# A change to a kernel

A Trainium2 kernel in Tile. Each change is traced through the code before it is run; then its result is given, and at the end why.

## The inputs

From the reference program:

~~~python
D_MODEL = 2048
BATCH = 1
SEQ = 256
DEPTH = 1
HGRN_WIDTH = D_MODEL // 2
HGRN_HEAD_DIM = 128
HGRN_HEADS = HGRN_WIDTH // HGRN_HEAD_DIM
HGRN_CHUNK = 64
ATTN_HEAD_DIM = 64
ATTN_HEADS = (D_MODEL // 2) // ATTN_HEAD_DIM
ATTN_KV_HEADS = 4
ATTN_WIDTH = ATTN_HEADS * ATTN_HEAD_DIM
KV_WIDTH = ATTN_KV_HEADS * ATTN_HEAD_DIM
WINDOW = 128
CONV_WIDTH = D_MODEL // 2
CONV_K = 3
N_BUCKETS = 32
MAX_DISTANCE = 128
ALPHA = (2.0 * DEPTH) ** 0.25
BETA = (8.0 * DEPTH) ** -0.25
LN_EPS = 1e-5
RMS_EPS = 1e-6
SPLIT_SIZES = (
    HGRN_WIDTH, HGRN_WIDTH, HGRN_WIDTH, HGRN_WIDTH,
    ATTN_WIDTH, KV_WIDTH, KV_WIDTH, ATTN_WIDTH,
    CONV_WIDTH, CONV_WIDTH, CONV_WIDTH, CONV_WIDTH,
    D_MODEL, D_MODEL, D_MODEL,
)
N_IN = sum(SPLIT_SIZES)
kernel_name = "hybrid_hgrn2_swa_sink_shortconv_gated_merge"
_first_inputs = setup_inputs
_narrow_inputs = setup_inputs
_drawn_inputs = setup_inputs
def setup_inputs(seed: int = 0) -> dict:
    key = jax.random.key(seed)
    ks = jax.random.split(key, 13)
    nrm = jax.random.normal
    f32 = jnp.float32
    return {
        "x": nrm(ks[0], (BATCH, SEQ, D_MODEL), f32),
        "w_in": nrm(ks[1], (DEPTH, D_MODEL, N_IN), f32) * D_MODEL ** -0.5,
        "w_proj_hgrn": nrm(ks[2], (DEPTH, HGRN_WIDTH, D_MODEL), f32) * (HGRN_WIDTH ** -0.5 * BETA),
        "w_proj_attn": nrm(ks[3], (DEPTH, ATTN_WIDTH, D_MODEL), f32) * (ATTN_WIDTH ** -0.5 * BETA),
        "w_proj_conv": nrm(ks[4], (DEPTH, CONV_WIDTH, D_MODEL), f32) * (CONV_WIDTH ** -0.5 * BETA),
        "w_out": nrm(ks[5], (DEPTH, D_MODEL, D_MODEL), f32) * (D_MODEL ** -0.5 * BETA),
        "lb_param": nrm(ks[6], (DEPTH, HGRN_WIDTH), f32) * 0.5,
        "hgrn_norm_g": 1.0 + 0.02 * nrm(ks[7], (DEPTH, HGRN_WIDTH), f32),
        "attn_sinks": nrm(ks[8], (DEPTH, ATTN_HEADS), f32),
        "conv_w": nrm(ks[9], (DEPTH, CONV_K, CONV_WIDTH), f32) * CONV_K ** -0.5,
        "rel_bias": nrm(ks[10], (N_BUCKETS, ATTN_HEADS), f32) * 0.1,
        "ln_g": 1.0 + 0.02 * nrm(ks[11], (DEPTH, D_MODEL), f32),
        "ln_b": 0.02 * nrm(ks[12], (DEPTH, D_MODEL), f32),
    }
def setup_inputs(seed=0):
    import zlib
    import numpy as np
    out = dict(_first_inputs(seed))
    spreads = {}
    factors = {'w_proj_attn': 2.895,
     'hgrn_norm_g': 8.0,
     'attn_sinks': 8.0,
     'rel_bias': 8.0,
     'ln_g': 2.91,
     'ln_b': 2.906}
    for name, (base, spread) in spreads.items():
        noise = np.random.default_rng([zlib.crc32(name.encode()), seed]).standard_normal(out[name].shape)
        drawn = base * np.exp(spread * noise) if base else spread * noise
        out[name] = __import__('jax').numpy.asarray(drawn.astype(out[name].dtype))
    for name, factor in factors.items():
        out[name] = (out[name] * factor).astype(out[name].dtype)
    return out
def setup_inputs(seed=0):
    out = dict(_narrow_inputs(seed))
    wider = {'hgrn_norm_g': 5.31, 'attn_sinks': 3.42, 'ln_g': 3.27, 'ln_b': 3.27}
    for name, times in wider.items():
        mean = out[name].mean()
        out[name] = (mean + times * (out[name] - mean)).astype(out[name].dtype)
    return out
def setup_inputs(seed=0):
    import zlib
    import numpy as np
    out = dict(_drawn_inputs(seed))
    spreads = {}
    factors = {}
    for name, (base, spread) in spreads.items():
        noise = np.random.default_rng([zlib.crc32(name.encode()), seed]).standard_normal(out[name].shape)
        drawn = base * np.exp(spread * noise) if base else spread * noise
        out[name] = __import__('jax').numpy.asarray(drawn.astype(out[name].dtype))
    for name, factor in factors.items():
        out[name] = (out[name] * factor).astype(out[name].dtype)
    return out
~~~

## The kernel

This version passes the check below.

~~~python
import math
from contextlib import ExitStack
import numpy as np
import concourse.bass as bass
import concourse.tile as tile
from concourse import mybir
from concourse.masks import make_identity
F32 = mybir.dt.float32
F32R = mybir.dt.float32r
U8 = mybir.dt.uint8
AF = mybir.ActivationFunctionType
ALU = mybir.AluOpType
AX = mybir.AxisListType
P = 128
T = 256
D = 2048
KT = D // P
NC = 512
HW = 1024
HD = 128
AH = 16
DH = 64
KVH = 4
ALPHA = 2.0 ** 0.25
LN_EPS = 1e-5
RMS_EPS = 1e-6
NEG = -3.0e38
LEVELS = (4, 8, 16)
EYE, NEAR, FAR, MASKS = 0, {1: 128, 2: 192}, 320, 512
BIG = 2.0 ** 64
LN_BIG = 64.0 * math.log(2.0)
HALF = 1024
W2 = 8
WARM = 2
POOL = 512
AI, AG = 0, 2
AQ, AFG, BQ, BG, BK, BV = 0, 4, 8, 12, 16, 17
CB, CC, CX, CG = 18, 22, 26, 30
MA, MB, MC = 34, 42, 50
def hybrid_kernel(ctx, tc, a, out):
    nc = tc.nc
    PSUM = bass.MemoryType.PSUM
    const = ctx.enter_context(tc.tile_pool(name="const", bufs=1))
    rawp = ctx.enter_context(tc.tile_pool(name="rawp", bufs=3))
    hip = ctx.enter_context(tc.tile_pool(name="hip", bufs=4))
    lop = ctx.enter_context(tc.tile_pool(name="lop", bufs=4))
    w8 = ctx.enter_context(tc.tile_pool(name="w8", bufs=12))
    w4 = ctx.enter_context(tc.tile_pool(name="w4", bufs=7))
    sm = ctx.enter_context(tc.tile_pool(name="sm", bufs=4))
    drp = ctx.enter_context(tc.tile_pool(name="drp", bufs=1, space=bass.MemoryType.DRAM))
    accp = ctx.enter_context(tc.tile_pool(name="accp", bufs=4, space=PSUM))
    bgp = ctx.enter_context(tc.tile_pool(name="bgp", bufs=4, space=PSUM))
    def t8(shape, name, dt=F32):
        return w8.tile(shape, dt, tag="w8", name=name)
    def t4(shape, name, dt=F32):
        return w4.tile(shape, dt, tag="w4", name=name)
    def t2(shape, name, dt=F32):
        return w4.tile(shape, dt, tag="w2", name=name, bufs=W2)
    def bank(name):
        return bgp.tile([P, NC], F32, tag="bg", name=name)
    def f32(ap):
        return ap.bitcast(F32)
    xs = [t8([P, 4, 2, T], f"xs{i}", F32R) for i in range(4)]
    def split_to(dst, src):
        nc.scalar.copy(out=dst[:, :, 0], in_=src)
        nc.vector.tensor_sub(out=dst[:, :, 1], in0=src, in1=f32(dst[:, :, 0]))
    def load_x(k0, n):
        xr = t4([P, n, T], f"xr{k0}")
        nc.sync.dma_start(out=xr, in_=a["xT"][:, k0 : k0 + n])
        return xs[k0 // 4][:, k0 % 4 : k0 % 4 + n], xr
    tasks = []
    def pump(n=1):
        while n and tasks:
            try:
                next(tasks[0])
                n -= 1
            except StopIteration:
                tasks.pop(0)
    def load_granule(src):
        raw = rawp.tile([P, 2, HALF], F32, tag="raw", name="raw")
        nc.sync.dma_start(out=raw, in_=src.rearrange("p (s n) -> p s n", s=2))
        return raw
    def split_w(r, hi=None, lo=None):
        hi = hi if hi is not None else hip.tile([P, HALF], F32R, tag="hi", name="hi")
        lo = lo if lo is not None else lop.tile([P, HALF], F32R, tag="lo", name="lo")
        nc.scalar.copy(out=hi, in_=r)
        nc.vector.tensor_sub(out=lo, in0=r, in1=f32(hi))
        return hi, lo
    def first_granule(src, k0, pieces):
        raw = rawp.tile([P, 2 * HALF], F32, tag="raw", name="raw")
        loaded = []
        at = 0
        for n in pieces:
            x = load_x(k0 + at, n)
            c = slice(at * NC, (at + n) * NC)
            nc.sync.dma_start(out=raw[:, c], in_=src[:, c])
            loaded.append((x, c))
            at += n
        halves = []
        for x, c in loaded:
            split_to(*x)
            if c.start % HALF == 0:
                halves.append((hip.tile([P, HALF], F32R, tag="hi", name="hi"), lop.tile([P, HALF], F32R, tag="lo", name="lo")))
            w = slice(c.start % HALF, c.start % HALF + c.stop - c.start)
            split_w(raw[:, c], *[y[:, w] for y in halves[-1]])
        return halves
    def accumulators():
        return [accp.tile([P, NC], F32, tag="acc", name="acc") for _ in range(2)]
    def rows(acc, xk, hi, lo, ts, first, last):
        nc.tensor.matmul(out=acc, lhsT=xk[:, 0, ts], rhs=hi, start=first, stop=False)
        nc.tensor.matmul(out=acc, lhsT=xk[:, 1, ts], rhs=hi, start=False, stop=False)
        nc.tensor.matmul(out=acc, lhsT=xk[:, 0, ts], rhs=lo, start=False, stop=last)
    def columns(acc, xk, hi, lo, first, last):
        if not first:
            nc.tensor.matmul(out=acc[:, :T], lhsT=lo, rhs=xk[:, 0], start=False, stop=False)
        nc.tensor.matmul(out=acc, lhsT=hi, rhs=xk, start=first, stop=last)
        if first:
            nc.tensor.matmul(out=acc[:, :T], lhsT=lo, rhs=xk[:, 0], start=False, stop=False)
    def gemm(src, xs, n, major, first=None):
        acc = accumulators()
        per = HALF // n
        kt = src.shape[0] * 2 * per
        k = 0
        for g in range(src.shape[0]):
            if first:
                halves = first_granule(src[g], k, first[g])
            else:
                raw = load_granule(src[g])
            for s in range(2):
                hi, lo = halves[s] if first else split_w(raw[:, s])
                for j in range(per):
                    xk = xs[k // 4][:, k % 4]
                    for b in range(2):
                        c = slice(b * P, b * P + P)
                        if major == "rows":
                            w = slice(j * n, j * n + n)
                            rows(acc[b][:, :n], xk, hi[:, w], lo[:, w], c, k == 0, k == kt - 1)
                        else:
                            w = slice(j * n + b * P, j * n + b * P + P)
                            columns(acc[b], xk, hi[:, w], lo[:, w], k == 0, k == kt - 1)
                    k += 1
                pump()
        return acc
    def rows512(c, first=None):
        return gemm(a["w_rows"][c], xs, NC, "rows", first)
    def columns256(c):
        return gemm(a["w_cols"][c], xs, T, "columns")
    def total(out, acc, p=slice(0, P)):
        rest = sm.tile([P, T], F32, name="rest", bufs=3)
        nc.scalar.copy(out=rest[p], in_=acc[p, T:])
        nc.vector.tensor_add(out=out, in0=acc[p, :T], in1=rest[p])
    def swish(out, x, scale=1.0):
        nc.scalar.activation(out=out, in_=x, func=AF.Sigmoid)
        nc.vector.scalar_tensor_tensor(out=out, in0=x, scalar=scale, in1=out, op0=ALU.mult, op1=ALU.mult)
    def constants():
        c = {}
        c["ident"] = const.tile([P, P], F32, name="ident")
        make_identity(nc, c["ident"])
        one = t2([P, P], "one")
        nc.vector.memset(one, 1.0)
        c["ones"] = const.tile([P, P], F32R, name="ones")
        nc.vector.tensor_copy(out=c["ones"], in_=one)
        c["mhalf"] = const.tile([P, 8], F32, name="mhalf")
        nc.vector.memset(c["mhalf"], -0.5)
        c["lnw"] = const.tile([P, 1], F32, name="lneps")
        nc.vector.memset(c["lnw"], LN_EPS)
        c["mask"] = const.tile([P, MASKS], U8, name="mask")
        mask = t4([P, MASKS], "maskf")
        nc.sync.dma_start(out=mask, in_=a["mask"])
        nc.vector.tensor_copy(out=c["mask"], in_=mask)
        c["gn"] = const.tile([P, HW], F32, name="gn")
        nc.sync.dma_start(out=c["gn"], in_=a["hgrn_norm_g"].partition_broadcast(P))
        c["cw"] = const.tile([P, 8, 3], F32, name="cw")
        nc.sync.dma_start(out=c["cw"], in_=a["conv_w"])
        c["sink"] = const.tile([P, AH], F32, name="sink")
        nc.sync.dma_start(out=c["sink"], in_=a["attn_sinks"].partition_broadcast(P))
        c["nsink"] = const.tile([P, AH], F32, name="nsink")
        nc.vector.tensor_scalar_mul(c["nsink"], c["sink"], -1.0)
        lbp = sm.tile([P, 8], F32, name="lbp")
        nc.sync.dma_start(out=lbp, in_=a["lb_param"])
        e = sm.tile([P, 8], F32, name="lbe")
        nc.vector.tensor_sub(out=e, in0=lbp, in1=lbp)
        nc.scalar.activation(out=e, in_=e, func=AF.Exp)
        r = sm.tile([P, 8], F32, name="lbr")
        nc.vector.reciprocal(out=r, in_=e)
        nc.vector.tensor_mul(out=e, in0=e, in1=r)
        c["lb"] = const.tile([P, 8], F32, name="lb")
        nc.vector.tensor_sub(out=c["lb"], in0=e, in1=e)
        c["oml"] = const.tile([P, 8], F32, name="oml")
        nc.vector.tensor_scalar(out=c["oml"], in0=c["lb"], scalar1=-1.0, scalar2=1.0,
                                op0=ALU.mult, op1=ALU.add)
        return c
    def load_bias(c):
        rb = sm.tile([32, AH], F32, name="rb")
        nc.gpsimd.dma_start(out=rb, in_=a["rel_bias"])
        oh = t4([32, 384], "oh")
        nc.gpsimd.dma_start(out=oh, in_=a["onehot"])
        neg = t4([AH, 384], "neg")
        nc.gpsimd.dma_start(out=neg, in_=a["negmask"].partition_broadcast(AH))
        ps = bank("bias_ps")
        nc.tensor.matmul(out=ps[:AH, :384], lhsT=rb, rhs=oh, start=True, stop=True)
        nc.vector.tensor_add(out=neg, in0=ps[:AH, :384], in1=neg)
        dr = drp.tile([AH, 384], F32, name="bias_dr")
        nc.gpsimd.dma_start(out=dr, in_=neg)
        c["bias"] = dr
    def transpose_pairs(srcs, name):
        for i in range(0, len(srcs), 2):
            ps = bank(name)
            for j in range(2):
                for t in range(2):
                    o = (2 * j + t) * P
                    nc.tensor.transpose(out=ps[:, o : o + P], in_=srcs[i + j][t], identity=C["ident"])
            yield i, ps.rearrange("p (j t) -> p j t", j=2)
    def rows_out(acc, name, silu=False):
        y = t4([P, 2, NC], name)
        for t in range(2):
            if silu:
                swish(y[:, t], acc[t])
            else:
                nc.scalar.copy(out=y[:, t], in_=acc[t])
        return y
    def forget(hf, u, f, acc):
        for b in range(2):
            total(f[:, b], acc[b])
        nc.scalar.activation(out=f, in_=f, func=AF.Sigmoid)
        for b in range(2):
            h = 4 * hf + 2 * u + b
            nc.vector.tensor_scalar(out=f[:, b], in0=f[:, b], scalar1=C["oml"][:, h : h + 1],
                                    scalar2=C["lb"][:, h : h + 1], op0=ALU.mult, op1=ALU.add)
    def hgrn(hf, fk, q, v, gate):
        f, k = fk[:, 0], fk[:, 1]
        nc.vector.tensor_scalar(out=k, in0=f, scalar1=-1.0, scalar2=1.0, op0=ALU.mult, op1=ALU.add)
        yield
        ps_ = t8([P, 2, 4, T], "PS")
        pre, suf = ps_[:, 0], ps_[:, 1]
        big = t4([P, 4, T], "big")
        nc.vector.tensor_scalar(out=big, in0=f, scalar1=2.0**-32, scalar2=BIG, op0=ALU.is_lt, op1=ALU.mult)
        nc.vector.scalar_tensor_tensor(out=pre, in0=big, scalar=1.0, in1=f, op0=ALU.max, op1=ALU.mult)
        nc.scalar.activation(out=pre, in_=pre, func=AF.Ln)
        yield
        nc.vector.scalar_tensor_tensor(out=pre, in0=big, scalar=-LN_BIG / BIG, in1=pre, op0=ALU.mult, op1=ALU.add)
        nc.gpsimd.memset(suf, 0.0)
        yield
        st = t8([P, 4, 2, P], "st")
        nc.gpsimd.memset(st, 0.0)
        kp = t8([P, 2, 4, T], "kp")
        nc.gpsimd.memset(kp, 0.0)
        def near(e, dst, mask):
            hi, lo = t2([P, 512], "nh", F32R), t2([P, 512], "nl", F32R)
            nc.scalar.copy(out=hi, in_=e)
            nc.vector.tensor_sub(out=lo, in0=e, in1=f32(hi))
            yield
            ps = bank("near")
            nc.tensor.matmul(out=ps, lhsT=C["ones"], rhs=hi, start=True, stop=False)
            nc.tensor.matmul(out=ps, lhsT=C["ones"], rhs=lo, start=False, stop=True)
            r = mask.shape[-1]
            nc.vector.copy_predicated(out=dst, mask=mask, data=ps.rearrange("p (x b r) -> p x b r", x=dst.shape[1], r=r))
        for i in range(2):
            e = t2([P, 2, T], "e")
            nc.vector.tensor_mul(out=e, in0=q[:, 2 * i : 2 * i + 2], in1=k[:, 2 * i : 2 * i + 2])
            yield from near(e.rearrange("p h t -> p (h t)"), st[:, 2 * i : 2 * i + 2].rearrange("p h t (o r) -> p (h t) o r", o=1),
                 C["mask"][:, EYE : EYE + P].rearrange("p (a o r) -> p a o r", a=1, o=1).to_broadcast([P, 4, 1, P]))
            yield
        s01 = None
        for n, h in enumerate((1, 2, 4, 8, 16, 32, 64, 128)):
            nb = T // (2 * h)
            def halves(x, h=h):
                y = x.rearrange("p h t -> p (h t)").rearrange("p (b two r) -> p b two r", two=2, r=h)
                return y[:, :, 0], y[:, :, 1]
            qlo, qup = halves(q)
            klo, kup = halves(k)
            plo, pup = halves(pre)
            slo, sup = halves(suf)
            flo, fup = halves(f)
            qc = t2([P, 4, P], "qc")
            qv = qc.rearrange("p h t -> p (h t)").rearrange("p (b r) -> p b r", r=h)
            kk = kp[:, n % 2]
            if h == 1:
                nc.vector.tensor_mul(out=qv, in0=qup, in1=fup)
                kv = klo
            else:
                eu = t2([P, 512], "eu")
                el = t2([P, 512], "el")
                euv = eu.rearrange("p (b r) -> p b r", r=h)
                elv = el.rearrange("p (b r) -> p b r", r=h)
                nc.scalar.activation(out=euv, in_=pup, func=AF.Exp)
                nc.scalar.activation(out=elv, in_=slo, func=AF.Exp)
                nc.vector.tensor_mul(out=qv, in0=qup, in1=euv)
                kv = elv if h == 2 else halves(kk)[0]
                nc.vector.tensor_mul(out=kv, in0=klo, in1=elv)
            if h < 128:
                nc.vector.tensor_add(out=slo, in0=slo, in1=pup[:, :, h - 1 : h].to_broadcast([P, 4 * nb, h]))
                nc.vector.tensor_add(out=pup, in0=pup, in1=plo[:, :, h - 1 : h].to_broadcast([P, 4 * nb, h]))
            yield
            if h < 128:
                b = 64 // h
                dst = st.rearrange("p h t (b two r) -> p (h t) b two r", two=2, r=h)[:, :, :, 1]
            if h <= 2:
                for j in range(h):
                    e = t2([P, 512], "e")
                    nc.vector.tensor_mul(out=e.rearrange("p (b r) -> p b r", r=h), in0=qv,
                                         in1=kv[:, :, j : j + 1].to_broadcast([P, 4 * nb, h]))
                    yield from near(e, dst, C["mask"][:, NEAR[h] + 64 * j : NEAR[h] + 64 * j + 64]
                         .rearrange("p (a b r) -> p a b r", a=1, r=h).to_broadcast([P, 8, b, h]))
                    yield
                continue
            ps = bank("lev")
            if 32 <= h < 128:
                for hd in range(4):
                    for t in range(2):
                        for i in range(b):
                            s_ = slice(2 * h * i, 2 * h * i + h)
                            o = (2 * hd + t) * h
                            nc.tensor.matmul(out=ps[s_, o : o + h],
                                             lhsT=kk[:, hd, t * P + s_.start : t * P + s_.stop],
                                             rhs=qc[:, hd, t * 64 + i * h : t * 64 + i * h + h], start=True, stop=True)
                for i in range(b):
                    s_ = slice(2 * h * i, 2 * h * i + h)
                    nc.scalar.copy(out=dst[s_, :, i], in_=ps[s_, : 8 * h].rearrange("p (x r) -> p x r", x=8))
            elif h < 128:
                for hd in range(4):
                    for t in range(2):
                        o = (2 * hd + t) * 64
                        nc.tensor.matmul(out=ps[:, o : o + 64], lhsT=kk[:, hd, t * P : t * P + P],
                                         rhs=qc[:, hd, t * 64 : t * 64 + 64], start=True, stop=True)
                m = (C["mask"][:, FAR + 64 * (n - 2) : FAR + 64 * (n - 1)]
                     .rearrange("p (a b r) -> p a b r", a=1, r=h).to_broadcast([P, 8, b, h]))
                nc.vector.copy_predicated(out=dst, mask=m, data=ps.rearrange("p (x b r) -> p x b r", x=8, r=h))
            else:
                for hd in range(4):
                    nc.tensor.matmul(out=ps[:, hd * P : hd * P + P], lhsT=kk[:, hd, 0:P], rhs=qc[:, hd],
                                     start=True, stop=True)
                s01 = t2([P, 4, P], "s01")
                nc.scalar.copy(out=s01, in_=ps.rearrange("p (h t) -> p h t", h=4))
            yield
        ss = sm.tile([P, 8], F32, name="ss")
        pvs = []
        for t in range(2):
            ps = bank("pv")
            for hd in range(4):
                c = slice(hd * P, hd * P + P)
                if t:
                    nc.tensor.matmul(out=ps[:, c], lhsT=s01[:, hd], rhs=v[:, 0, c], start=True, stop=False)
                nc.tensor.matmul(out=ps[:, c], lhsT=st[:, hd, t], rhs=v[:, t, c], start=(t == 0), stop=True)
            for hd in range(4):
                sq = sm.tile([P, P], F32, name="sq", bufs=1)
                nc.scalar.activation(out=sq, in_=ps[:, hd * P : hd * P + P], func=AF.Square,
                                     accum_out=ss[:, 4 * t + hd : 4 * t + hd + 1])
            pvs.append(ps)
            yield
        nc.vector.tensor_scalar(out=ss, in0=ss, scalar1=1.0 / HD, scalar2=RMS_EPS, op0=ALU.mult, op1=ALU.add)
        rs = sm.tile([P, 8], F32, name="rs")
        nc.gpsimd.tensor_tensor(out=rs, in0=ss, in1=C["mhalf"], op=ALU.pow)
        o = t4([P, 2, NC], "oa")
        for t in range(2):
            for hd in range(4):
                c = slice(hd * P, hd * P + P)
                nc.vector.scalar_tensor_tensor(out=o[:, t, c], in0=pvs[t][:, c], scalar=rs[:, 4 * t + hd : 4 * t + hd + 1],
                                               in1=gate[:, t, c], op0=ALU.mult, op1=ALU.mult)
        yield
        outs["a"].append(t8([P, 4, 2, T], "oa", F32R))
        for i, ps in transpose_pairs([[o[:, t, h * P : h * P + P] for t in range(2)] for h in range(4)], "oaT"):
            split_to(outs["a"][hf][:, i : i + 2], ps)
            yield
    def attn(hf, q, kz, v, gate):
        bias = t8([P, 8, 256], "bias")
        dr = C["bias"]
        nc.gpsimd.dma_start(
            out=bias, in_=bass.AP(dr.tensor, dr.offset + hf * 8 * 384, [[1, P], [384, 8], [1, 256]]))
        bias = bias.rearrange("p (two x) k -> p x two k", two=2)
        yield
        yield
        y = t4([P, 4, T], "yb")
        hh = slice(8 * hf, 8 * hf + 8)
        sink = C["sink"][:, hh].rearrange("p (two x) -> p x two", two=2)
        nsink = C["nsink"][:, hh].rearrange("p (two x) -> p x two", two=2)
        for blk in range(2):
            nk = 128 * (blk + 1)
            for g in range(2):
                xx = slice(2 * g, 2 * g + 2)
                s = t4([P, 2, 2, nk], "s")
                for x in range(2):
                    if x == 0 or blk:
                        ps = bank("sc")
                    o_ = (x * 2 * nk) % NC
                    for i, (m, n) in enumerate(((0, 0), (1, 0), (0, 1))):
                        nc.tensor.matmul(out=ps[:, o_ : o_ + 2 * nk], lhsT=q[:, 2 * g + x, m, blk * P : blk * P + P],
                                         rhs=kz[n][:, hf, :, 0:nk], start=(i == 0), stop=(i == 2))
                    if blk:
                        nc.vector.scalar_tensor_tensor(
                            out=s[:, x], in0=ps.rearrange("p (two k) -> p two k", two=2), scalar=DH**-0.5,
                            in1=bias[:, 2 * g + x, :, nk - 1 :: -1], op0=ALU.mult, op1=ALU.add)
                if not blk:
                    for x in range(2):
                        nc.vector.scalar_tensor_tensor(
                            out=s[:, x], in0=ps[:, x * 256 : x * 256 + 256].rearrange("p (two k) -> p two k", two=2),
                            scalar=DH**-0.5, in1=bias[:, 2 * g + x, :, nk - 1 :: -1], op0=ALU.mult, op1=ALU.add)
                nm = sm.tile([P, 2, 2], F32, name="nm")
                nc.vector.tensor_reduce(out=nm, in_=s, op=ALU.max, axis=AX.X, negate=True)
                nc.vector.tensor_tensor(out=nm, in0=nm, in1=nsink[:, xx], op=ALU.min)
                es = sm.tile([P, 2, 2], F32, name="es")
                nc.vector.tensor_add(out=es, in0=nm, in1=sink[:, xx])
                den = sm.tile([P, 2, 2], F32, name="den")
                nc.scalar.activation(out=es, in_=es, func=AF.Exp)
                for x in range(2):
                    for w in range(2):
                        nc.scalar.activation(out=s[:, x, w], in_=s[:, x, w], func=AF.Exp, bias=nm[:, x, w : w + 1],
                                             accum_out=den[:, x, w : w + 1])
                nc.vector.tensor_add(out=den, in0=den, in1=es)
                nc.vector.reciprocal(out=den, in_=den)
                nc.vector.tensor_mul(out=s, in0=s, in1=den.rearrange("p x (w o) -> p x w o", o=1)
                                     .to_broadcast([P, 2, 2, nk]))
                yield
                yield
                yield
                pT = [t4([P, blk + 1, NC], "pT", F32R) for _ in range(2)]
                for j in range(blk + 1):
                    ps = bank("pT")
                    for x in range(4):
                        nc.tensor.transpose(out=ps[:, x * P : x * P + P], in_=s[:, x // 2, x % 2, j * P : j * P + P],
                                            identity=C["ident"])
                    nc.scalar.copy(out=pT[0][:, j], in_=ps)
                    nc.vector.tensor_sub(out=pT[1][:, j], in0=ps, in1=f32(pT[0][:, j]))
                yield
                yield
                ps = bank("pvb")
                c = slice(hf * P, hf * P + P)
                for j in range(blk + 1):
                    for i, (m, n) in enumerate(((0, 0), (1, 0), (0, 1))):
                        nc.tensor.matmul(out=ps, lhsT=v[m][:, j, c], rhs=pT[n][:, j],
                                         start=(j == 0 and i == 0), stop=(j == blk and i == 2))
                for w in range(2):
                    r = slice(64 * w, 64 * w + 64)
                    q_ = slice(blk * P, blk * P + P)
                    nc.vector.tensor_mul(out=y[r, xx, q_], in0=ps[r].rearrange("p (x two q) -> p x two q", x=2, two=2)[:, :, w],
                                         in1=gate[r, xx, q_])
                yield
        outs["b"].append(t8([P, 4, 2, T], "ob", F32R))
        split_to(outs["b"][hf], y)
    def conv(u):
        acc = columns256(CC + u)
        h = t2([P, 2, T], "hc")
        for b in range(2):
            total(h[:, b], acc[b])
        acc = columns256(CX + u)
        y = t2([P, 2, T], "yc")
        for b in range(2):
            total(y[:, b], acc[b])
        hp = t4([P, 2, T + 2], "hp")
        nc.vector.memset(hp[:, :, 0:2], 0.0)
        nc.vector.tensor_mul(out=hp[:, :, 2:], in0=h, in1=y)
        for b in range(2):
            w = C["cw"][:, 2 * u + b]
            nc.scalar.mul(out=y[:, b], in_=hp[:, b, 0:T], mul=w[:, 0:1])
            for j in (1, 2):
                nc.vector.scalar_tensor_tensor(out=y[:, b], in0=hp[:, b, j : j + T], scalar=w[:, j : j + 1],
                                               in1=y[:, b], op0=ALU.mult, op1=ALU.add)
        acc = columns256(CG + u)
        for b in range(2):
            total(h[:, b], acc[b])
        g = t2([P, 2, T], "gc")
        swish(g, h)
        nc.vector.tensor_mul(out=y, in0=y, in1=g)
        acc = columns256(CB + u)
        for b in range(2):
            total(h[:, b], acc[b])
        nc.vector.tensor_mul(out=y, in0=y, in1=h)
        if u % 2 == 0:
            outs["c"].append(t8([P, 4, 2, T], "oc", F32R))
        split_to(outs["c"][-1][:, 2 * (u % 2) : 2 * (u % 2) + 2], y)
    C = {}
    outs = {"a": [], "b": [], "c": []}
    warm = t2([P, NC], "warm")
    nc.vector.memset(warm, 0.0)
    ps = bank("warm")
    for _ in range(WARM):
        nc.tensor.matmul(out=ps, lhsT=warm[:, :P], rhs=warm, start=True, stop=True)
    first = ((1, 1, 2), (2, 2), (2, 2), (2, 2))
    for hf in range(2):
        v = rows_out(rows512(AI + hf, None if hf else first), "va")
        q = t4([P, 4, T], "qa")
        for u in range(2):
            acc = columns256(AQ + 2 * hf + u)
            qr = t2([P, 2, T], "qr")
            for b in range(2):
                total(qr[:, b], acc[b])
            swish(q[:, 2 * u : 2 * u + 2], qr, HD**-0.5)
        if hf == 0:
            C.update(constants())
        fk = t8([P, 2, 4, T], "fk")
        for u in range(2):
            forget(hf, u, fk[:, 0, 2 * u : 2 * u + 2], columns256(AFG + 2 * hf + u))
        gate = rows_out(rows512(AG + hf), "ga", silu=True)
        nc.gpsimd.tensor_mul(out=gate, in0=gate,
                             in1=C["gn"][:, hf * NC : hf * NC + NC].rearrange("p (o n) -> p o n", o=1)
                             .to_broadcast([P, 2, NC]))
        tasks.append(hgrn(hf, fk, q, v, gate))
    conv(0)
    load_bias(C)
    acc = gemm(a["w_cols"][BV], xs, T, "rows")
    vb = t4([P, 2, 2, KVH * DH], "vb", F32R)
    vb = [vb[:, i] for i in range(2)]
    for t in range(2):
        nc.scalar.copy(out=vb[0][:, t], in_=acc[t][:, 0:T])
        nc.vector.tensor_sub(out=vb[1][:, t], in0=acc[t][:, 0:T], in1=f32(vb[0][:, t]))
    acc = columns256(BK)
    kr = t2([P, 2, T], "kr")
    kz = [t8([P, 2, 2, T], f"kz{i}", F32R) for i in range(2)]
    for b in range(2):
        nc.gpsimd.memset(f32(kz[b]), 0.0)
        total(kr[:, b], acc[b])
    for w in range(2):
        r = slice(64 * w, 64 * w + 64)
        nc.scalar.copy(out=kz[0][r, :, w], in_=kr[r])
        nc.vector.tensor_sub(out=kz[1][r, :, w], in0=kr[r], in1=f32(kz[0][r, :, w]))
    for hf in range(2):
        gate = t4([P, 4, T], "gb")
        for u in range(2):
            acc = columns256(BG + 2 * hf + u)
            gr = t2([P, 2, T], "gr")
            for b in range(2):
                total(gr[:, b], acc[b])
            swish(gate[:, 2 * u : 2 * u + 2], gr)
        q = t8([P, 4, 2, T], "qb", F32R)
        for u in range(2):
            acc = columns256(BQ + 2 * hf + u)
            qr = t2([P, 2, T], "qr")
            for b in range(2):
                total(qr[:, b], acc[b])
            split_to(q[:, 2 * u : 2 * u + 2], qr)
        tasks.append(attn(hf, q, kz, vb, gate))
    for u in range(1, 4):
        conv(u)
    pump(100)
    ms = []
    branches = ((MA, "w_proj_hgrn", "a"), (MB, "w_proj_attn", "b"), (MC, "w_proj_conv", "c"))
    for d in range(8):
        m = t2([P, 2, T], "merged")
        for n, (mc, wp, br) in enumerate(branches):
            acc = columns256(mc + d)
            sg = t2([P, 2, T], "sg")
            for b in range(2):
                total(sg[:, b], acc[b])
            nc.scalar.activation(out=sg, in_=sg, func=AF.Sigmoid)
            acc = gemm(a[wp][d], outs[br], T, "columns")
            y = m if n == 0 else t2([P, 2, T], "y")
            for b in range(2):
                total(y[:, b], acc[b])
            nc.vector.tensor_mul(out=y, in0=y, in1=sg)
            if n:
                nc.vector.tensor_add(out=m, in0=m, in1=y)
        if d % 2 == 0:
            ms.append(t8([P, 4, 2, T], "m", F32R))
        split_to(ms[-1][:, 2 * (d % 2) : 2 * (d % 2) + 2], m)
    xr = [t8([P, D], f"xres{t}") for t in range(2)]
    z = xr
    for t in range(2):
        nc.scalar.dma_start(out=xr[t], in_=a["x"][t * P : t * P + P])
    lg, lb = t8([P, D], "lg"), t8([P, D], "lbt")
    nc.scalar.dma_start(out=lg, in_=a["ln_g"].partition_broadcast(P))
    nc.scalar.dma_start(out=lb, in_=a["ln_b"].partition_broadcast(P))
    stats = [sm.tile([P, 8, 6], F32, name=f"stats{t}", bufs=1) for t in range(2)]
    def residual(t, c, acc):
        nc.vector.scalar_tensor_tensor(out=z[t][:, c], in0=xr[t][:, c], scalar=ALPHA, in1=acc,
                                       op0=ALU.mult, op1=ALU.add)
        for at in range(c.start, c.stop, T):
            nc.vector.bn_stats(out=stats[t][:, at // T], in_=z[t][:, at : at + T])
    def layer_norm(t):
        mv = sm.tile([P, 2], F32, name="mv")
        nc.vector.bn_aggr(out=mv, in_=stats[t])
        neg = sm.tile([P, 1], F32, name="nmean")
        nc.vector.tensor_scalar_mul(neg, mv[:, 0:1], -1.0)
        rstd = sm.tile([P, 1], F32, name="rstd")
        nc.scalar.activation(out=rstd, in_=mv[:, 1:2], func=AF.Sqrt, bias=C["lnw"])
        nc.vector.reciprocal(out=rstd, in_=rstd)
        pools = [slice(0, POOL // 2), slice(POOL // 2, POOL)]
        for c in pools:
            nc.scalar.activation(out=z[t][:, c], in_=z[t][:, c], func=AF.Identity, bias=neg)
            nc.gpsimd.tensor_mul(out=z[t][:, c], in0=z[t][:, c], in1=lg[:, c])
        step = (D - POOL) // 3
        for c in pools[:1] + [slice(at, at + step) for at in range(POOL, D, step)] + pools[1:]:
            y = z[t][:, c]
            if c in pools:
                nc.scalar.mul(out=y, in_=y, mul=rstd)
                nc.gpsimd.tensor_add(out=y, in0=y, in1=lb[:, c])
            else:
                nc.vector.scalar_tensor_tensor(out=y, in0=y, scalar=mv[:, 0:1], in1=lg[:, c],
                                               op0=ALU.subtract, op1=ALU.mult)
                nc.vector.scalar_tensor_tensor(out=y, in0=y, scalar=rstd, in1=lb[:, c], op0=ALU.mult, op1=ALU.add)
            (nc.scalar if c in pools else nc.sync).dma_start(out=out[t * P : t * P + P, c], in_=y)
    for n in range(3):
        acc = gemm(a["w_out"][n], ms, NC, "rows")
        for t in range(2):
            residual(t, slice(n * NC, n * NC + NC), acc[t])
    parts = []
    for g in range(4):
        raw = load_granule(a["w_out"][3, g])
        for s in range(2):
            if g >= 2:
                parts.append(split_w(raw[:, s]))
            else:
                if s == 0:
                    h8, l8 = t8([P, 2, HALF], "h8", F32R), t8([P, 2, HALF], "l8", F32R)
                parts.append(split_w(raw[:, s], h8[:, s], l8[:, s]))
    for t, at, n in ((0, 0, NC), (1, 0, T), (1, T, T)):
        acc = accp.tile([P, NC], F32, tag="acc", name="acc")[:, :n]
        for k in range(KT):
            hi, lo = parts[k // 2]
            w = slice(k % 2 * NC + at, k % 2 * NC + at + n)
            rows(acc, ms[k // 4][:, k % 4], hi[:, w], lo[:, w], slice(t * P, t * P + P), k == 0, k == KT - 1)
        residual(t, slice(3 * NC + at, 3 * NC + at + n), acc)
        if at + n == NC:
            layer_norm(t)
def _weights(w, n):
    k, m = w.shape
    per = 2 * HALF // n
    return np.ascontiguousarray(
        w.reshape(k // (P * per), per, P, m // n, n).transpose(3, 0, 2, 1, 4)
    ).reshape(m // n, k // (P * per), P, 2 * HALF)
def _w_in(w):
    segment = lambda at, width: w[:, at : at + width]
    in_rows = [segment(2048, HW), segment(3072, HW)]
    in_cols = [segment(0, HW), segment(1024, HW), _paired(segment(4096, HW)), _paired(segment(5632, HW)),
               segment(5120, 256), segment(5376, 256), segment(6656, 4 * HW), segment(10752, 3 * D)]
    return (np.concatenate([_weights(x, NC) for x in in_rows]), np.concatenate([_weights(x, T) for x in in_cols]))
def _paired(w):
    k = w.shape[0]
    return w.reshape(k, 2, 2, 4, DH).transpose(0, 1, 3, 2, 4).reshape(k, HW)
def _shape_constants():
    n_buckets, max_distance = 32, 128
    dist = np.arange(128)
    exact = n_buckets // 2
    logd = (np.log(np.maximum(dist, 1).astype(np.float32) / np.float32(exact))
            / np.float32(math.log(max_distance / exact))).astype(np.float32)
    large = exact + (logd * np.float32(n_buckets - exact)).astype(np.int32)
    bucket = np.where(dist < exact, dist, np.minimum(large, n_buckets - 1))
    onehot = np.zeros((32, 384), np.float32)
    negmask = np.full((384,), NEG, np.float32)
    for r in range(128):
        onehot[bucket[r], 127 + r] = 1.0
        negmask[127 + r] = 0.0
    mask = np.zeros((P, MASKS), np.float32)
    mask[:, EYE : EYE + P] = np.eye(P)
    for c in range(64):
        for h in (1, 2):
            for j in range(h):
                mask[2 * h * (c // h) + j, NEAR[h] + 64 * j + c] = 1
        for n, h in enumerate(LEVELS):
            b = c // h
            mask[2 * h * b : 2 * h * b + h, FAR + 64 * n + c] = 1
    return onehot, negmask, mask
def kernel(**inputs):
    import concourse.bacc as bacc
    from concourse.bass_utils import run_bass_kernel_spmd
    i = {k: np.asarray(v) for k, v in inputs.items()}
    onehot, negmask, mask = _shape_constants()
    x = np.ascontiguousarray(i["x"][0])
    w_rows, w_cols = _w_in(i["w_in"][0])
    arrays = {
        "x": x,
        "xT": np.ascontiguousarray(x.T.reshape(KT, P, T).transpose(1, 0, 2)),
        "w_rows": w_rows,
        "w_cols": w_cols,
        "w_proj_hgrn": _weights(i["w_proj_hgrn"][0], T),
        "w_proj_attn": _weights(_paired(i["w_proj_attn"][0].T).T, T),
        "w_proj_conv": _weights(i["w_proj_conv"][0], T),
        "w_out": _weights(i["w_out"][0], NC),
        "lb_param": np.ascontiguousarray(i["lb_param"][0].reshape(8, P).T),
        "hgrn_norm_g": np.ascontiguousarray(i["hgrn_norm_g"][0]),
        "attn_sinks": np.ascontiguousarray(i["attn_sinks"][0]),
        "conv_w": np.ascontiguousarray(i["conv_w"][0].reshape(3, 8, P).transpose(2, 1, 0)),
        "rel_bias": np.ascontiguousarray(i["rel_bias"]),
        "ln_g": np.ascontiguousarray(i["ln_g"][0]),
        "ln_b": np.ascontiguousarray(i["ln_b"][0]),
        "onehot": onehot,
        "negmask": negmask,
        "mask": mask,
    }
    nc = bacc.Bacc("TRN2", target_bir_lowering=False, num_devices=1)
    aps = {
        k: nc.dram_tensor(f"in_{k}", v.shape, mybir.dt.from_np(v.dtype), kind="ExternalInput").ap()
        for k, v in arrays.items()
    }
    out = nc.dram_tensor("out", (T, D), F32, kind="ExternalOutput").ap()
    with tile.TileContext(nc) as tc, ExitStack() as ctx:
        hybrid_kernel(ctx, tc, aps, out)
    r = run_bass_kernel_spmd(nc, [{f"in_{k}": v for k, v in arrays.items()}], core_ids=[0])
    return r.results[0]["out"].reshape(1, T, D)
~~~

## The check

Each version is built for the chip and then run in the instruction-level simulator with its race detector on. The run must end, and the outputs must be finite and agree with the reference within bounds. A version can fail by a data race, a semaphore race, a deadlock, NaN or inf, wrong values, a read of memory that it has not written, or a refusal by the build. The simulator fills memory that was never written with NaN and refuses most reads of bytes that still belong to an earlier tile. Tile gives a tile its slot at its first write; tiles of one tag take their slots in the order in which the code first writes them, while other ready work may be reordered; a deadlock over slots is found when the kernel is built.

## Change 1, to the kernel above

~~~diff
--- before.py
+++ after.py
@@ -320,12 +320,18 @@
             elif h < 128:
                 for hd in range(4):
                     for t in range(2):
-                        o = (2 * hd + t) * 64
-                        nc.tensor.matmul(out=ps[:, o : o + 64], lhsT=kk[:, hd, t * P : t * P + P],
-                                         rhs=qc[:, hd, t * 64 : t * 64 + 64], start=True, stop=True)
-                m = (C["mask"][:, FAR + 64 * (n - 2) : FAR + 64 * (n - 1)]
-                     .rearrange("p (a b r) -> p a b r", a=1, r=h).to_broadcast([P, 8, b, h]))
-                nc.vector.copy_predicated(out=dst, mask=m, data=ps.rearrange("p (x b r) -> p x b r", x=8, r=h))
+                        o = (2 * hd + t) * 16
+                        for i in range(4):
+                            nc.tensor.matmul(out=ps[32 * i : 32 * i + 32, o : o + 16],
+                                             lhsT=kk[:, hd, t * P + 32 * i : t * P + 32 * i + 32],
+                                             rhs=qc[:, hd, t * 64 + 16 * i : t * 64 + 16 * i + 16],
+                                             start=True, stop=True)
+                for i in range(4):
+                    r_ = slice(32 * i, 32 * i + 32)
+                    m = (C["mask"][r_, FAR + 64 * (n - 2) + 16 * i : FAR + 64 * (n - 2) + 16 * i + 16]
+                         .rearrange("p (a b r) -> p a b r", a=1, r=h).to_broadcast([32, 8, 16 // h, h]))
+                    nc.vector.copy_predicated(out=dst[r_, :, 16 // h * i : 16 // h * (i + 1)], mask=m,
+                                              data=ps[r_, : 8 * 16].rearrange("p (x b r) -> p x b r", x=8, r=h))
             else:
                 for hd in range(4):
                     nc.tensor.matmul(out=ps[:, hd * P : hd * P + P], lhsT=kk[:, hd, 0:P], rhs=qc[:, hd],
~~~

### Trace

**Step 1. The diff.** There is one hunk, in the `elif h < 128` branch of `hgrn`, reached for h = 4, 8, 16 (n = 2, 3, 4).
- `o` changes from `(2*hd+t)*64` to `(2*hd+t)*16`.
- One [128, 64] matmul becomes four [32, 16] matmuls into `ps[32*i : 32*i+32, o : o+16]`. `ps` is `bank("lev")`, tag `bg`. Both `lhsT` and `rhs` are sliced along the free dimension.
- One `copy_predicated` over 128 partitions becomes four over 32 partitions each. `mask`, `dst` and `ps` are sliced at `r_`.
- No tile, tag or pool is added. Tile places the semaphores.

**Step 2. What the old code kept.** For one (hd, t), output partition p is key token `t*P + p`. Output column c (0..63) is the c-th upper-half query of that 128-token block.
- `qc` is [P, 4, 128], viewed flat as 512 columns `(b r)` with r = h. Head hd owns 128 columns and block t owns 64 of them.
- Column c belongs to pair `c // h`, whose tokens are `2h*(c//h) .. 2h*(c//h) + 2h - 1`.
- The mask is built by `mask[2*h*b : 2*h*b + h, FAR + 64*n + c] = 1` with `b = c // h`.

Do all set rows for columns 16i..16i+15 lie in partitions 32i..32i+31?
- h = 4, i = 0: b = 0..3, rows 0-3, 8-11, 16-19, 24-27.
- h = 4, i = 3: columns 48..63, b = 12..15, rows 96-99 up to 120-123.
- h = 8, i = 1: columns 16..31, b = 2, 3, rows 32-39 and 48-55.
- h = 16, i = 2: columns 32..47, b = 2, rows 64-79.
- h = 16, i = 3: b = 3, rows 96-111.

Every set mask element falls in a diagonal 32×16 block, and those are exactly the blocks the new loop computes.

**Step 3. Matmul indices.** `lhsT=kk[:, hd, t*P + 32*i : +32]` is [128, 32], `rhs` is [128, 16], the output is [32, 16].
- First trip (hd 0, t 0, i 0): o = 0, keys 0..31, queries 0..15.
- Middle trip (hd 1, t 1, i 2): o = 48, keys 192..223, queries 96..111, partitions 64..95.
- Last trip (hd 3, t 1, i 3): o = 112, keys 224..255 of 256, queries 112..127 of 128, partitions 96..127, columns 112..127.

All indices are in range. `kp` was zeroed by `nc.gpsimd.memset(kp, 0.0)` and its lower halves are written through `kv`. Entries left over from level n−2 in the upper halves reach only rows that the mask leaves out, as before. `qc` is fully written through `qv`.

**Step 4. Are the PSUM bytes written before they are read?** The reads are `ps[r_, :128]`. The 8 values of o cover columns 0..127, and the 4 values of i cover partitions 0..127. The whole region that is read has been written under this tile. Columns 128..511 are neither written nor read.

**Step 5. Written-bits.** Each matmul has `start=True, stop=True`. The Trainium skill, "PSUM — Partial Sum Buffer", states that such a matmul clears bits and not data, over the bank in the quadrants it writes. Nothing here accumulates, so clearing a neighbour's bits leaves its data readable and correct.

**Step 6. Shapes of the predicated copy.** `dst` is [P, 8, 64/h, h], with x = (hd t) = `2*hd + t`, which matches `o / 16`.
- h = 4: `16 // h` = 4. The `dst` slice is b = 4i..4i+3, shape [32, 8, 4, 4]. The data view is x = 8, b = 4, r = 4, which is 128 columns.
- h = 8: b = 2i..2i+1, shape [32, 8, 2, 8].
- h = 16: b = i, shape [32, 8, 1, 16].
- `16 // h * i` parses as `(16 // h) * i`.
- The mask columns start at `320 + 64*(n-2) + 16*i`. The largest end is 320 + 128 + 48 + 16 = 512 = `MASKS`.

Mask, data and destination start on the same partition 32i, so the SBUF operands share a quadrant. Only one tensor input comes from PSUM. The `dst` elements no longer visited had mask 0 and keep the zero from `nc.gpsimd.memset(st, 0.0)`. The values are the same as before.

**Step 7. Can concurrent TensorE writes collide in the bank?** The four matmuls per (hd, t) are column tiles at (0, 32i). Both operands start at partition 0 with K = 128, so all share one row tile. The PSUM page cited in step 5 allows different column tiles into one bank on disjoint partitions and forbids only different row tiles. All four `copy_predicated` calls are issued after all 32 matmuls on the tile `ps`, and Tile orders them behind those writes. The four vector instructions touch disjoint partitions of `st`. No race is formed.

**Step 8. Is each output start partition legal?** The starts are 0, 32, 64 and 96.
- The passing branch `32 <= h < 128` uses `slice(2*h*i, ...)`. For h = 32 it starts at 0 and 64; for h = 64 it starts at 0.
- Starts 32 and 96 are therefore new for a matmul output in this kernel.
- The Trainium skill, "TensorE: Matmul & The Clock Gate", lists tile positions 0/32/64/96 and reports a 16-tile 4×4 packing that includes column position 96.
- The same page marks quadrant 3 in its XBUS table as having a hardware bug and being unsupported. Its column-only measurement with M = 32 uses three tiles, not four.

The matmul at i = 3 is a column-only tile of width 32 at position 96 with full K. That is the fourth column tile, the one the column-only measurement stops short of. The page gives support both ways, and the builder's own check of the start partition is not among the printed lines.

**Step 9. Slots and space.** `bank("lev")` is still taken once per level and released after the last vector read. Allocation order is unchanged and no space is added, so no new slot cycle arises.

**Step 10. Weighing.** Indices, coverage, written-bits, shapes and ordering all close in steps 2 to 7 and 9. If the kernel builds, its outputs should match those of the passing version. The one open point is `out=ps[96:128, o : o + 16]`, first met at hf 0, h = 4, hd 0, t 0, i = 3, during tracing and before any simulation. The listed position 96 and the 4×4 packing speak for acceptance. The unsupported fourth column group and the three-tile column measurement speak for refusal, and that warning bears directly on this operand form. The forecast is a refusal by the build at that matmul, with a pass as the close alternative.

Verdict before the run: the build refuses it (chance of passing: 42 in 100).

### Result

The version passed the check. It also gave the right result on a Trainium2 chip.

## Why change 1 passed

A near version read memory that it had not written, or went out of bounds:

~~~text
RuntimeError: Attempt to read data for psum tensor lev_1281 (id: 27) accessed memory that's potentially conflicting with
  - near_990 (line 60, 
~~~

From that version to this one:

~~~diff
--- before.py
+++ after.py
@@ -321,13 +321,16 @@
                 for hd in range(4):
                     for t in range(2):
+                        o = (2 * hd + t) * 16
                         for i in range(4):
-                            o = (2 * hd + t) * 64 + 16 * i
                             nc.tensor.matmul(out=ps[32 * i : 32 * i + 32, o : o + 16],
                                              lhsT=kk[:, hd, t * P + 32 * i : t * P + 32 * i + 32],
                                              rhs=qc[:, hd, t * 64 + 16 * i : t * 64 + 16 * i + 16],
                                              start=True, stop=True)
-                m = (C["mask"][:, FAR + 64 * (n - 2) : FAR + 64 * (n - 1)]
-                     .rearrange("p (a b r) -> p a b r", a=1, r=h).to_broadcast([P, 8, b, h]))
-                nc.vector.copy_predicated(out=dst, mask=m, data=ps.rearrange("p (x b r) -> p x b r", x=8, r=h))
+                for i in range(4):
+                    r_ = slice(32 * i, 32 * i + 32)
+                    m = (C["mask"][r_, FAR + 64 * (n - 2) + 16 * i : FAR + 64 * (n - 2) + 16 * i + 16]
+                         .rearrange("p (a b r) -> p a b r", a=1, r=h).to_broadcast([32, 8, 16 // h, h]))
+                    nc.vector.copy_predicated(out=dst[r_, :, 16 // h * i : 16 // h * (i + 1)], mask=m,
+                                              data=ps[r_, : 8 * 16].rearrange("p (x b r) -> p x b r", x=8, r=h))
             else:
                 for hd in range(4):
~~~

The exposed place is the read of the `lev` bank, since each matmul now fills only a [32, 16] block. `o = (2 * hd + t) * 16` puts the four quadrant blocks in the same 16 columns, so 32 matmuls fill partitions 0..127, columns 0..127. `data=ps[r_, : 8 * 16]` reads exactly that. The mask's set rows for columns 16i..16i+15 lie in partitions 32i..32i+31, so no kept element is lost.

The near version used `o = (2 * hd + t) * 64 + 16 * i`, writing 16,384 of 65,536 elements, then read the whole bank through `ps.rearrange(...)`. The unwritten three quarters held an earlier tile's bytes; the message names `lev_1281` against `near_990`. The original kernel has the same whole-bank read, protected by eight [128, 64] matmuls covering 512 columns.

The deciding rule comes from the check and its message: most reads, that of `copy_predicated` here among them, may cover only bytes their tile wrote. The Trainium skill, "PSUM — Partial Sum Buffer", differs, stating that unwritten bytes keep old data and stay readable. Those elements have mask 0, so the near version was likely harmless on a chip (not run).

The output at partition 96 is legal: the Trainium skill, "TensorE: Matmul & The Clock Gate", lists positions 0/32/64/96. The build accepted it and the chip result was right.

The trace in hindsight. Step 10 went wrong, on step 8. Step 8 ended "The page gives support both ways", and step 10 said of the quadrant 3 warning that it "bears directly on this operand form". That link was assumed. The remark sits in the description of the `xbus_sel` table, a field that the page places on LDW/MM for trn1 and says moved elsewhere on trn2. The rule on tile positions is separate and direct: the column comes from the output's start partition, at 0/32/64/96. The code meets it: `ps[32 * i : 32 * i + 32, o : o + 16]` starts at 96 for i = 3, and both operands start at partition 0. The three-tile measurement states no limit, and the 16-tile packing uses the fourth column. "During tracing" also presumed a builder check that nothing printed shows. The numbers in steps 2 to 7 recount correctly, and step 4 closed the coverage risk that the near version failed.

To carry over. When a full-width matmul is split into 32-partition column tiles, check that the later PSUM read covers only blocks written under that tile, masked elements included. Judge the start partition of such a 32-partition output by the stated positions 0/32/64/96, not by a side remark on another field.
